# A change to a kernel

A Trainium2 kernel in Tile for eight cores. Each change is traced through the code before it is run; then its result is given, and at the end why.

## The inputs

From the reference program:

~~~python
D_MODEL = 1024
BATCH = 1
SEQ = 256
DEPTH = 1
HEAD_DIM = 64
N_FOX_HEADS = D_MODEL // 128
N_DIFF_HEADS = D_MODEL // 256
DIFF_V_DIM = 2 * HEAD_DIM
FOX_WIDTH = N_FOX_HEADS * HEAD_DIM
DIFF_QK_WIDTH = N_DIFF_HEADS * 2 * HEAD_DIM
DIFF_WIDTH = N_DIFF_HEADS * DIFF_V_DIM
MIX_WIDTH = FOX_WIDTH + DIFF_WIDTH
FOX_Q0 = 0
FOX_K0 = FOX_Q0 + FOX_WIDTH
FOX_V0 = FOX_K0 + FOX_WIDTH
FOX_F0 = FOX_V0 + FOX_WIDTH
DIFF_Q0 = FOX_F0 + N_FOX_HEADS
DIFF_K0 = DIFF_Q0 + DIFF_QK_WIDTH
DIFF_V0 = DIFF_K0 + DIFF_QK_WIDTH
IN_WIDTH = DIFF_V0 + DIFF_WIDTH
BLOCK_Q = 128
NUM_BUCKETS = 32
MAX_DISTANCE = 128
N_EXPERTS = 32
TOP_K = 4
D_FF = D_MODEL
SWIGLU_ALPHA = 1.702
SWIGLU_LIMIT = 7.0
MOE_BLOCK = 256
PLE_DIM = 256
NORM_EPS = 1e-6
NEG_INF = -1e30
kernel_name = 'hybrid_fox_diffattn_moe_ple'
_drawn_inputs = setup_float32
def setup_float32(seed: int = 0) -> dict:
    key = jax.random.key(0)
    ks = jax.random.split(key, 26)
    f32 = jnp.float32
    nrm = lambda k, shape, s: jax.random.normal(k, shape, f32) * s
    gain = lambda k, shape: 1.0 + 0.02 * jax.random.normal(k, shape, f32)
    return {
        'x': nrm(ks[0], (BATCH, SEQ, D_MODEL), 1.0),
        'p': nrm(ks[1], (DEPTH, BATCH, SEQ, PLE_DIM), 1.0),
        'rel_bias': nrm(ks[2], (NUM_BUCKETS, N_DIFF_HEADS), 0.3),
        'g_attn': gain(ks[3], (DEPTH, D_MODEL)),
        'w_in': nrm(ks[4], (DEPTH, D_MODEL, IN_WIDTH), D_MODEL ** -0.5),
        'b_f': 3.0 + 0.5 * jax.random.normal(ks[5], (DEPTH, N_FOX_HEADS), f32),
        'g_fox_q': gain(ks[6], (DEPTH, HEAD_DIM)),
        'g_fox_k': gain(ks[7], (DEPTH, HEAD_DIM)),
        'g_diff_q': gain(ks[8], (DEPTH, HEAD_DIM)),
        'g_diff_k': gain(ks[9], (DEPTH, HEAD_DIM)),
        'lambda_q1': nrm(ks[10], (DEPTH, HEAD_DIM), 0.1),
        'lambda_k1': nrm(ks[11], (DEPTH, HEAD_DIM), 0.1),
        'lambda_q2': nrm(ks[12], (DEPTH, HEAD_DIM), 0.1),
        'lambda_k2': nrm(ks[13], (DEPTH, HEAD_DIM), 0.1),
        'g_subln': gain(ks[14], (DEPTH, DIFF_V_DIM)),
        'w_out': nrm(ks[15], (DEPTH, MIX_WIDTH, D_MODEL), MIX_WIDTH ** -0.5),
        'g_mlp': gain(ks[16], (DEPTH, D_MODEL)),
        'w_router': nrm(ks[17], (DEPTH, D_MODEL, N_EXPERTS), D_MODEL ** -0.5),
        'b_router': nrm(ks[18], (DEPTH, N_EXPERTS), 0.01),
        'w1': nrm(ks[19], (DEPTH, N_EXPERTS, D_MODEL, 2 * D_FF), D_MODEL ** -0.5),
        'b1': nrm(ks[20], (DEPTH, N_EXPERTS, 2 * D_FF), 0.01),
        'w2': nrm(ks[21], (DEPTH, N_EXPERTS, D_FF, D_MODEL), D_FF ** -0.5),
        'b2': nrm(ks[22], (DEPTH, N_EXPERTS, D_MODEL), 0.01),
        'g_ple': gain(ks[23], (DEPTH, D_MODEL)),
        'w_ple_gate': nrm(ks[24], (DEPTH, D_MODEL, D_MODEL), D_MODEL ** -0.5),
        'w_ple_proj': nrm(ks[25], (DEPTH, PLE_DIM, D_MODEL), PLE_DIM ** -0.5),
    }
def setup_float32(seed=0):
    import zlib
    import numpy as np
    out = dict(_drawn_inputs(seed))
    spreads = {}
    factors = {'g_fox_q': 5.014,
     'g_fox_k': 5.149,
     'lambda_q1': 6.816,
     'g_subln': 2.746,
     'b1': 8.0,
     'b2': 8.0,
     'g_ple': 200.0,
     'b_router': 2.892}
    for name, (base, spread) in spreads.items():
        noise = np.random.default_rng([zlib.crc32(name.encode()), seed]).standard_normal(out[name].shape)
        drawn = base * np.exp(spread * noise) if base else spread * noise
        out[name] = __import__('jax').numpy.asarray(drawn.astype(out[name].dtype))
    for name, factor in factors.items():
        out[name] = (out[name] * factor).astype(out[name].dtype)
    return out
def setup_inputs():
    return {k: jnp.asarray(v).astype(jnp.bfloat16) for k, v in setup_float32(0).items()}
~~~

## The kernel

This version passes the check below.

~~~python
import math
import ml_dtypes
import numpy as np
import concourse.bass as bass
from concourse import mybir
BF = mybir.dt.bfloat16
F32 = mybir.dt.float32
I32 = mybir.dt.int32
ACT = mybir.ActivationFunctionType
ALU = mybir.AluOpType
AX = mybir.AxisListType
EX = ("core_a", "core_b", "hbm")
GROUPS = [list(range(8))]
NEG = -1e30
EPS = 1e-6
W_BUFS = 14
ORDER = mybir.DependencyInfo(mybir.DependencyClass.NoSync, mybir.DependencyReason.SCHED_ONLY)
def input_shard_spec():
    return {
        "w_out": (None, None, EX),
        "w_router": (None, EX, None),
        "w1": (None, EX, None, None),
        "b1": (None, EX, None),
        "w2": (None, EX, None, None),
        "b2": (None, EX, None),
    }
def _bucket(n):
    n = max(n, 0)
    if n < 16:
        return n
    nf = np.float32(max(n, 1))
    v = np.log(nf / np.float32(16)).astype(np.float32) / np.float32(math.log(128 / 16)) * np.float32(16)
    return min(16 + int(v), 31)
def _consts():
    i = np.arange(128)
    ident = np.eye(128)
    anti = np.eye(128)[::-1]
    mask = np.where(i[None, :] <= i[:, None], 0.0, NEG)
    su = (i[:, None] < i[None, :]).astype(np.float64)
    ones = np.ones((128, 128))
    iota = np.tile(np.arange(256)[None, :], (128, 1)).astype(np.float64)
    si = np.zeros((128, 2, 32))
    for a in range(2):
        for t in range(16):
            si[t::16, a, a * 16 + t] = 1.0
    blk = (i[:, None] % 32 == i[None, :] % 32).astype(np.float64)
    oh = np.zeros((128, 384))
    for m in range(383):
        n = 255 - m
        if n >= 0:
            oh[_bucket(n), m] = 1.0
        else:
            oh[32, m] = NEG
    pack = np.concatenate([ident, anti, mask, su, ones, iota, si.reshape(128, 64), blk], axis=1)
    own = np.zeros((8, 128, 2, 32))
    for c in range(8):
        for o in range(32):
            own[c, 16 * c + o % 16, o // 16, o] = 1.0
    return pack.astype(ml_dtypes.bfloat16), oh[:33].astype(ml_dtypes.bfloat16), own.reshape(8, 128, 64).astype(ml_dtypes.bfloat16)
def kernel(tc, ins, outs):
    nc = tc.nc
    V, A, T, G, SP = nc.vector, nc.scalar, nc.tensor, nc.gpsimd, nc.sync
    PSUM = bass.MemoryType.PSUM
    out = outs[0]
    x, p_in, w_in = ins["x"][0], ins["p"][0, 0], ins["w_in"][0]
    w_out, w_rt = ins["w_out"][0], ins["w_router"][0]
    w1, b1, w2, b2 = ins["w1"][0], ins["b1"][0], ins["w2"][0], ins["b2"][0]
    pack_np, oh_np, own_np = _consts()
    oh_d = nc.inline_tensor(oh_np, name="coh")
    pack_d = nc.inline_tensor(pack_np, name="cpack")
    own_d = nc.inline_tensor(own_np, name="cown")
    CW = pack_np.shape[1]
    A.preload_act_table_set("natural_log_exp_and_others")
    import contextlib
    st = contextlib.ExitStack()
    with st:
        cst = st.enter_context(tc.sbuf_pool(name="cst", bufs=1))
        wst = st.enter_context(tc.sbuf_pool(name="wst", bufs=W_BUFS))
        dr = st.enter_context(tc.tile_pool(name="dr", bufs=1, space=bass.MemoryType.DRAM))
        st.enter_context(tc.manual_schedule())
        ck = cst.tile([128, CW], BF, name="ck")
        x_sb = cst.tile([128, 2, 1024], BF, name="x_sb")
        PK = [cst.tile([128, 8, 98], F32, name=f"PK{a}") for a in range(2)]
        RS = [cst.tile([128, 1024], BF, name=f"RS{a}") for a in range(2)]
        own = cst.tile([128, 2, 32], BF, name="own")
        identf = cst.tile([128, 128], F32, name="identf")
        blkf = cst.tile([128, 128], F32, name="blkf")
        onesf = cst.tile([128, 128], F32, name="onesf")
        VT = cst.tile([128, 24], F32, name="VT")
        b1g = cst.tile([128, 32], F32, name="b1g")
        b1l = cst.tile([128, 32], F32, name="b1l")
        b2s = cst.tile([4, 1024], BF, name="b2s")
        pp = cst.tile([128, 256], BF, name="pp")
        br_t = cst.tile([128, 32], BF, name="br_t")
        epst = cst.tile([128, 1], F32, name="epst")
        pT = cst.tile([128, 2, 32], BF, name="pT")
        wpj = cst.tile([128, 2, 1024], BF, name="wpj")
        p_sb = cst.tile([32, 256], BF, name="p_sb")
        zer = cst.tile([128, 256], BF, name="zer")
        rt = cst.tile([128, 2], F32, name="rt")
        rt1 = cst.tile([128, 2], F32, name="rt1")
        swi = [[cst.tile([128, 4, 256], BF, name=f"{n}_{b}") for n in "gls"] for b in range(2)]
        ident = ck[:, 0:128]
        anti = ck[:, 128:256]
        maskc = ck[:, 256:384]
        su = ck[:, 384:512]
        ones = ck[:, 512:640]
        iota = ck[:, 640:896]
        si = ck[:, 896:960].rearrange("p (a o) -> p a o", a=2)
        blk = ck[:, 960:1088]
        def rsqrt(dst, src, tmp, scale):
            A.activation(tmp, src, ACT.Ln, bias=epst[:], scale=scale)
            A.activation(dst, tmp, ACT.Exp, scale=-0.5)
        with tc.sbuf_pool(name="at", bufs=1) as at:
            wi = at.tile([128, 8, 577], BF, name="wi")
            MX = [at.tile([128, 8, 2, 128], BF, name=f"MX{a}") for a in range(2)]
            mixT = [at.tile([128, 2, 128], BF, name=f"mixT{a}") for a in range(2)]
            pk = [at.tile([128, 98], F32, name=f"pk{a}") for a in range(2)]
            VA = at.tile([8, 128], BF, name="VA")
            VR = at.tile([8, 128], BF, name="VR")
            VL = at.tile([16, 128], BF, name="VL")
            rel = at.tile([33, 1], BF, name="rel")
            oht = at.tile([33, 384], BF, name="oht")
            oh = oht[:]
            bf_t = at.tile([128, 1], BF, name="bf_t")
            lams = at.tile([1, 4, 64], BF, name="lams")
            wo = at.tile([128, 8, 128], BF, name="wo")
            wr_b = at.tile([128, 32], BF, name="wr_b")
            BR = at.tile([32, 256], BF, name="BR")
            zz = at.tile([128, 512], BF, name="zz")
            UO = at.tile([128, 256], F32, name="UO")
            V.memset(VR[:], 1.25)
            V.memset(zz[:], 0.0)
            V.memset(rel[32:33, :], 1.0)
            V.memset(epst[:], EPS)
            V.memset(onesf[:], 1.0)
            V.memset(UO[:, 128:256], 1.0)
            bd = at.tile([128, 128], BF, name="bd")
            V.memset(bd[:], 0.0)
            for i in range(2):
                V.memset(bd[i * 64:(i + 1) * 64, i * 64:(i + 1) * 64], 1.0)
            for a in range(2):
                V.memset(pk[a][:, 97:98], 0.0)
            A.dma_start(out=ck[:, 0:128], in_=pack_d[:, 0:128])
            A.dma_start(out=VA[:], in_=ins["g_attn"][0].rearrange("(k p) -> k p", p=128))
            A.dma_start(out=oht[:], in_=oh_d[:, :])
            A.dma_start(out=ck[:, 128:], in_=pack_d[:, 128:])
            wsrc = w_in.rearrange("(k p) n -> p k n", p=128)
            for r, nm in enumerate(("g_diff_q", "g_diff_k", "g_fox_q", "g_fox_k")):
                G.dma_start(out=VR[r:r + 1, :].rearrange("o (h d) -> o h d", h=2), in_=ins[nm][:, :].unsqueeze(1).to_broadcast([1, 2, 64]))
            for i, lam_ in enumerate(("lambda_q1", "lambda_k1", "lambda_q2", "lambda_k2")):
                G.dma_start(out=lams[:, i, :], in_=ins[lam_][:, :])
            g_pid = G.partition_id()
            G.dma_start(out=wi[:, :, 576:577], in_=wsrc[:, :, bass.ds(g_pid + 1536, 1)])
            for a in range(2):
                SP.dma_start(out=x_sb[:, a, :], in_=x[a * 128:(a + 1) * 128, :])
            sp_pid = SP.partition_id()
            v_pid = V.partition_id()
            sp_d = sp_pid // 2
            SP.dma_start(out=rel[0:32, :], in_=ins["rel_bias"][:, bass.ds(sp_d, 1)])
            sp_h = sp_pid % 2
            cols = [
                (0, 128, sp_d * 128 + 1544),
                (128, 128, sp_d * 128 + 2056),
                (256, 64, sp_pid * 64),
                (320, 64, sp_pid * 64 + 512),
                (384, 64, sp_pid * 64 + 1024),
                (448, 64, sp_pid * 64 + 2568),
                (512, 64, sp_d * 128 + 2632 - sp_h * 64),
            ]
            def wload(cs):
                for o, wd, off in cs:
                    SP.dma_start(out=wi[:, :, o:o + wd], in_=wsrc[:, :, bass.ds(off, wd)])
            wload(cols[0:2])
            SP.dma_start(out=VR[4:5, 64:128], in_=ins["g_subln"][:, bass.ds(sp_h * 64, 64)])
            SP.dma_start(out=VR[5:6, :], in_=ins["g_mlp"][:, bass.ds(sp_pid * 128, 128)])
            SP.dma_start(out=bf_t[:], in_=ins["b_f"][0, bass.ds(sp_pid, 1)].partition_broadcast(128))
            wload(cols[2:])
            for hf in range(2):
                SP.dma_start(out=wo[hf * 64:(hf + 1) * 64, :, :], in_=w_out[hf * 512:(hf + 1) * 512, :].rearrange("(r i) n -> i r n", i=64))
            stream = []
            w1t, w2t = {}, {}
            def load(t, src):
                for o, i_ in zip(t, src):
                    stream.append(SP.dma_start(out=o, in_=i_))
            for e in range(4):
                s1 = w1[e].rearrange("(k p) n -> p k n", p=128)
                for j in range(4):
                    w1t[e, j] = t = wst.tile([128, 2, 2048], BF, name="wt")
                    hs = [(i, slice(n * 1024, (n + 1) * 1024)) for i in range(2) for n in range(2)]
                    load([t[:, i, n] for i, n in hs], [s1[:, 2 * j + i, n] for i, n in hs])
                if e == 3:
                    load([wpj[:, k, :] for k in range(2)], [ins["w_ple_proj"][0][k * 128:(k + 1) * 128, :] for k in range(2)])
                s2 = w2[e].rearrange("(k p) n -> p k n", p=128)
                for j in range(2):
                    w2t[e, j] = t = wst.tile([128, 4, 1024], BF, name="wt")
                    load([t[:, i, :] for i in range(4)], [s2[:, 4 * j + i, :] for i in range(4)])
            Wg = []
            for j in range(2):
                t = wst.tile([128, 4, 1024], BF, name="wt")
                load([t[:, i, :] for i in range(4)], [ins["w_ple_gate"][0][(4 * j + i) * 128:(4 * j + i + 1) * 128, :] for i in range(4)])
                Wg.append(t)
            for i in range(4, len(stream)):
                tc.add_manual_dep(stream[i].ins, stream[i - 4].ins.name,
                                  mybir.DependencyInfo(mybir.DependencyClass.Sync, mybir.DependencyReason.DATA),
                                  reason="throttle")
            ss = at.tile([128, 2], F32, name="ss")
            lnt = at.tile([128, 2], F32, name="lnt")
            rx = at.tile([128, 2], F32, name="rx")
            erow = at.tile([1, 256], BF, name="erow")
            rbrow = at.tile([1, 384], BF, name="rbrow")
            rb_d = dr.tile([1, 384], BF, name="rb_d")
            H = at.tile([128, 256], BF, name="H")
            xh = at.tile([128, 8, 256], BF, name="xh")
            xl = at.tile([128, 8, 256], BF, name="xl")
            xoc = at.tile([128, 2, 128], BF, name="xoc")
            v_sb = [at.tile([128, 192], BF, name=f"v{a}") for a in range(2)]
            fl = at.tile([128, 2], F32, name="fl")
            ga = at.tile([128, 8], F32, name="ga")
            bff = at.tile([128, 1], F32, name="bff")
            sq = [at.tile([128, 256], BF, name=f"sq{c}") for c in range(3)]
            rr = [at.tile([128, 256], F32, name=f"rr{c}") for c in range(3)]
            lf = at.tile([128, 2], F32, name="lf")
            fa = at.tile([128, 2], F32, name="fa")
            fqT = at.tile([65, 256], F32, name="fqT")
            fkT = at.tile([65, 256], F32, name="fkT")
            dqT = at.tile([128, 256], F32, name="dqT")
            dkT = at.tile([128, 256], F32, name="dkT")
            lamn = at.tile([128, 1], F32, name="lamn")
            gqf = at.tile([128, 1], F32, name="gqf")
            gqd = at.tile([128, 1], F32, name="gqd")
            gm = at.tile([128, 1], F32, name="gm")
            wr_f = at.tile([128, 32], F32, name="wr_f")
            lp = at.tile([1, 2, 64], F32, name="lp")
            ls = at.tile([1, 4], F32, name="ls")
            nm = [at.tile([128, 3], F32, name=f"nm{a}") for a in range(2)]
            sm = [at.tile([128, 3], F32, name=f"sm{a}") for a in range(2)]
            rs = [at.tile([128, 4], F32, name=f"rs{a}") for a in range(2)]
            E = [at.tile([128, 3, 128 * (a + 1)], BF, name=f"E{a}") for a in range(2)]
            eT = [[at.tile([128, a + 1, 128], BF, name=f"eT{a}{i}") for i in range(2)] for a in range(2)]
            mix = [at.tile([128, 128], F32, name=f"mix{a}") for a in range(2)]
            oj = at.tile([128, 128], F32, name="oj")
            so = at.tile([128, 3, 2], F32, name="so")
            with tc.tile_pool(name="ps1", bufs=1, space=PSUM) as ps1, \
                    tc.collective(replica_groups=GROUPS, shared_outs=[MX[0][:], MX[1][:]], sems=2) as cc:
                def bank():
                    return ps1.tile([128, 512], F32, name="bk", bufs=8)
                xt = [bank()[:].bitcast(BF).rearrange("p (k t) -> p k t", k=4) for _ in range(2)]
                tiny = bank()
                PT = [bank() for _ in range(3)]
                pb = [bank() for _ in range(2)]
                def warm(n):
                    for _ in range(n):
                        T.matmul(pb[1][:], zz[:, 0:128], zz[:], start=True, stop=True)
                warm(7)
                gps = tiny[:, 0:4].bitcast(BF)
                T.transpose(gps, VA[:], ident[0:8, 0:8])
                V.tensor_copy(ga[:], gps)
                V.tensor_copy(identf[:], ident)
                for k in range(8):
                    for a in range(2):
                        T.transpose(xt[k % 2][:, k // 2, a * 128:(a + 1) * 128], x_sb[:, a, k * 128:(k + 1) * 128], ident)
                rbp = tiny[0:1, 64:448]
                T.matmul(rbp, rel[:], oh, start=True, stop=True)
                warm(4)
                for k in range(8):
                    if k % 2:
                        V.tensor_scalar(xh[:, k, :], xt[1][:, k // 2, :], ga[:, k:k + 1], None, op0=ALU.mult)
                    else:
                        A.activation(xh[:, k, :], xt[0][:, k // 2, :], ACT.Copy, scale=ga[:, k:k + 1])
                V.tensor_copy(xoc[:], x_sb[:, :, bass.ds(v_pid * 128, 128)])
                V.tensor_copy(rbrow[:], rbp)
                for k in range(8):
                    V.scalar_tensor_tensor(xl[:, k, :], xt[k % 2][:, k // 2, :], ga[:, k:k + 1], xh[:, k, :], op0=ALU.mult, op1=ALU.subtract)
                G.memset(fqT[64:65, :], 1.0)
                G.dma_start(out=rb_d[:], in_=rbrow[:])
                G.dma_start(out=H[:], in_=_hankel(rb_d[:]))
                G.dma_start(out=wr_b[:], in_=w_rt[:, :])
                G.dma_start(out=VL[0:8, :], in_=ins["g_mlp"][0].rearrange("(k p) -> k p", p=128))
                G.dma_start(out=VL[8:16, :], in_=ins["g_ple"][0].rearrange("(k p) -> k p", p=128))
                G.dma_start(out=BR[:], in_=b1.rearrange("e (f n) -> (e f) n", n=256))
                G.dma_start(out=br_t[:], in_=ins["b_router"][0].partition_broadcast(128))
                G.dma_start(out=b2s[:], in_=b2[:, :])
                pv_ = p_in.rearrange("(a s t) d -> s a t d", a=2, s=8)
                for a in range(2):
                    G.dma_start(out=p_sb[a * 16:(a + 1) * 16, :], in_=pv_[bass.ds(g_pid, 1), a].rearrange("s t d -> (s t) d"))
                G.dma_start(out=own[:], in_=own_d[bass.ds(g_pid, 1), :, :].rearrange("o p f -> (o p) f").rearrange("p (a f) -> p a f", a=2))
                for a in range(2):
                    A.activation(x_sb[:, a, :], x_sb[:, a, :], ACT.Square, accum_out=ss[:, a:a + 1])
                G.memset(zer[:], 0.0)
                for b in range(2):
                    for t in swi[b]:
                        G.memset(t[:], 0.0)
                def chunk(c, i):
                    for k in range(8):
                        T.matmul(PT[c][:, 0:256], wi[:, k, c * 128:(c + 1) * 128], (xh, xl)[i][:, k, :], start=k == 0 and i == 0, stop=k == 7 and i == 1)
                def vproj(a):
                    for k in range(8):
                        T.matmul(pb[a][:, 0:192], xh[:, k, a * 128:(a + 1) * 128], wi[:, k, 384:576], start=k == 0, stop=k == 7)
                def fproj(a):
                    for k in range(8):
                        T.matmul(tiny[:, 400 + a:401 + a], xh[:, k, a * 128:(a + 1) * 128], wi[:, k, 576:577], start=k == 0, stop=k == 7)
                def square(c):
                    A.activation(sq[c][:], PT[c][:, 0:256], ACT.Square)
                def norm(c):
                    T.matmul(PT[c][:, 256:512], bd[:], sq[c][:], start=True, stop=False)
                    T.matmul(PT[c][:, 256:512], ones[0:1, :], erow[:], start=False, stop=True)
                    A.activation(rr[c][:], PT[c][:, 256:512], ACT.Ln, scale=1.0 / 64)
                    A.activation(rr[c][:], rr[c][:], ACT.Exp, scale=-0.5)
                chunk(0, 0)
                chunk(1, 0)
                for a in range(2):
                    T.transpose(tiny[0:1, 64 + a * 128:192 + a * 128], ss[:, a:a + 1], identf[:])
                rsqrt(rx[:], ss[:], lnt[:], 1.0 / 1024)
                chunk(0, 1)
                square(0)
                V.tensor_scalar(erow[:], tiny[0:1, 64:320], 64 * EPS / 1024, 64 * EPS * EPS, op0=ALU.mult, op1=ALU.add)
                chunk(1, 1)
                norm(0)
                square(1)
                vps = tiny[:, 8:12].bitcast(BF)
                T.transpose(vps, VR[:], ident[0:8, 0:8])
                V.tensor_copy(VT[:, 16:24], vps)
                V.scalar_tensor_tensor(gqd[:], VT[:, 16:17], 0.125, VT[:, 17:18], op0=ALU.mult, op1=ALU.mult)
                V.scalar_tensor_tensor(gqf[:], VT[:, 18:19], 0.125, VT[:, 19:20], op0=ALU.mult, op1=ALU.mult)
                V.tensor_tensor(lp[:], lams[:, 0::2, :], lams[:, 1::2, :], op=ALU.mult)
                V.tensor_reduce(ls[:, 0:2], lp[:], axis=AX.X, op=ALU.add)
                V.tensor_copy(bff[:], bf_t[:])
                chunk(2, 0)
                norm(1)
                A.activation(ls[:, 2:4], ls[:, 0:2], ACT.Exp)
                V.tensor_tensor(UO[:, 0:128], su, ident, op=ALU.add)
                V.scalar_tensor_tensor(dqT[:], PT[0][:, 0:256], gqd[:], rr[0][:], op0=ALU.mult, op1=ALU.mult)
                V.scalar_tensor_tensor(ls[:, 0:1], ls[:, 3:4], -0.2, ls[:, 2:3], op0=ALU.add, op1=ALU.subtract)
                for a in range(2):
                    fproj(a)
                for a in range(2):
                    V.tensor_scalar(fl[:, a:a + 1], tiny[:, 400 + a:401 + a], rx[:, a:a + 1], bff[:], op0=ALU.mult, op1=ALU.add)
                V.scalar_tensor_tensor(fa[:], fl[:], -1.0, fl[:], op0=ALU.mult, op1=ALU.min)
                A.activation(fa[:], fa[:], ACT.Exp)
                A.activation(fa[:], fa[:], ACT.Ln, bias=1.0)
                V.tensor_tensor(dkT[:], PT[1][:, 0:256], rr[1][:], op=ALU.mult)
                V.scalar_tensor_tensor(lf[:], fl[:], 0.0, fa[:], op0=ALU.min, op1=ALU.subtract)
                chunk(2, 1)
                square(2)
                vproj(0)
                T.matmul(tiny[:, 4:5], onesf[0:1, :], ls[:, 0:1], start=True, stop=True)
                V.tensor_copy(lamn[:], tiny[:, 4:5])
                cps = bank()[0:1, 0:256]
                T.matmul(cps, lf[:, 0:1], UO[:], start=True, stop=False)
                T.matmul(cps[:, 128:256], lf[:, 1:2], UO[:, 0:128], start=False, stop=True)
                SS = [[None] * 3 for _ in range(2)]
                def sdiff(a):
                    ke = 128 * (a + 1)
                    sl = slice(a * 128, (a + 1) * 128)
                    for j in range(2):
                        js = slice(j * 64, (j + 1) * 64)
                        SS[a][j] = s = bank()[:, 0:ke]
                        T.matmul(s, dqT[js, sl], dkT[js, 0:ke], start=True, stop=False)
                        T.matmul(s, anti, H[:, 256 - ke:256], start=False, stop=True)
                def sfox(a):
                    ke = 128 * (a + 1)
                    sl = slice(a * 128, (a + 1) * 128)
                    SS[a][2] = s = bank()[:, 0:ke]
                    T.matmul(s, fqT[:, sl], fkT[:, 0:ke], start=True, stop=False)
                    T.matmul(s[:, sl], ident, maskc, start=False, stop=True)
                def soft(a, i):
                    V.tensor_reduce(nm[a][:, i:i + 1], SS[a][i], axis=AX.X, op=ALU.max, negate=True)
                    A.activation(E[a][:, i, :], SS[a][i], ACT.Exp, bias=nm[a][:, i:i + 1], accum_out=sm[a][:, i:i + 1])
                def comb(a):
                    V.reciprocal(rs[a][:, 0:2], sm[a][:, 0:2])
                    V.scalar_tensor_tensor(rs[a][:, 3:4], rs[a][:, 1:2], lamn[:], sm[a][:, 0:1], op0=ALU.mult, op1=ALU.mult)
                    V.scalar_tensor_tensor(E[a][:, 0, :], E[a][:, 1, :], rs[a][:, 3:4], E[a][:, 0, :], op0=ALU.mult, op1=ALU.add)
                def ptr(a, i):
                    t = bank()[:].bitcast(BF)[:, 0:128 * (a + 1)].rearrange("p (b t) -> p b t", b=a + 1)
                    for b in range(a + 1):
                        T.transpose(t[:, b, :], E[a][:, (2, 0)[i], b * 128:(b + 1) * 128], ident)
                    (V.tensor_copy if i else A.copy)(eT[a][i][:], t)
                op = [None, None]
                def pv(a, i):
                    if op[a] is None:
                        op[a] = bank()
                    cs = (slice(0, 64), slice(64, 192))[i]
                    for b in range(a + 1):
                        T.matmul(op[a][:, cs], eT[a][i][:, b, :], v_sb[b][:, cs], start=b == 0, stop=b == a)
                def subln():
                    for a in range(2):
                        A.activation(oj[:], op[a][:, 64:192], ACT.Square, scale=rs[a][:, 0:1], accum_out=so[:, 0, a:a + 1])
                    rsqrt(so[:, 2, :], so[:, 0, :], so[:, 1, :], 1.0 / 128)
                    for a in range(2):
                        V.tensor_scalar(mix[a][:, 0:64], op[a][:, 0:64], rs[a][:, 2:3], None, op0=ALU.mult)
                    for a in range(2):
                        V.tensor_scalar(mix[a][:, 64:128], op[a][:, 64:128], rs[a][:, 0:1], so[:, 2, a:a + 1], op0=ALU.mult, op1=ALU.mult)
                def send(a):
                    mp = bank()[:, 0:128]
                    T.transpose(mp, mix[a][:], identf[:])
                    A.activation(mixT[a][:, 0, :], mp, ACT.Copy, scale=gm[:])
                    V.scalar_tensor_tensor(mixT[a][:, 1, :], mp, gm[:], mixT[a][:, 0, :], op0=ALU.mult, op1=ALU.subtract)
                    return cc.remote_dma_broadcast_einops(MX[a][:], mixT[a][:], remote_sem=cc.sems[a], repeat="R p a f -> S p R a f")
                norm(2)
                vproj(1)
                for a in range(2):
                    A.activation(v_sb[a][:], pb[a][:, 0:192], ACT.Copy, scale=rx[:, a:a + 1])
                V.tensor_scalar(fkT[64:65, :], cps, -1.0, None, op0=ALU.mult)
                sdiff(0)
                sdiff(1)
                V.scalar_tensor_tensor(fqT[0:64, :], PT[2][0:64, 0:256], gqf[0:64, :], rr[2][0:64, :], op0=ALU.mult, op1=ALU.mult)
                V.tensor_tensor(fkT[0:64, :], PT[2][64:128, 0:256], rr[2][64:128, :], op=ALU.mult)
                soft(0, 0)
                soft(0, 1)
                soft(1, 0)
                soft(1, 1)
                sfox(0)
                sfox(1)
                soft(0, 2)
                comb(0)
                soft(1, 2)
                comb(1)
                ptr(0, 1)
                ptr(1, 1)
                ptr(0, 0)
                ptr(1, 0)
                for a in range(2):
                    V.reciprocal(rs[a][:, 2:3], sm[a][:, 2:3])
                V.tensor_scalar(gm[:], VT[:, 20:21], 0.8, None, op0=ALU.mult)
                pv(0, 1)
                pv(1, 1)
                pv(0, 0)
                pv(1, 0)
                subln()
                inc0 = send(0)
                inc1 = send(1)
                V.tensor_copy(wr_f[:], wr_b[:])
                V.tensor_copy(blkf[:], blk)
                wz = bank()
                for _ in range(8):
                    T.matmul(wz[:], ident, ck[:, 0:512], start=True, stop=True)
                cc.wait_inc(cc.sems[0], inc0, acquire=[MX[0][:]])
                cc.wait_inc(cc.sems[1], inc1, acquire=[MX[1][:]])
            with tc.tile_pool(name="ps3", bufs=1, space=PSUM) as ps3, \
                    tc.collective(replica_groups=GROUPS, shared_outs=[PK[0][:], PK[1][:]], sems=2) as cc:
                hp, htp, lp_ = [[ps3.tile([128, n], F32, name=f"{nm}{a}") for a in range(2)] for nm, n in (("hp", 128), ("htp", 128), ("lp_", 32))]
                ho, hT, hj = [[at.tile([128, 128], F32, name=f"{nm}{a}") for a in range(2)] for nm in ("ho", "hT", "hj")]
                def hproj(a, rr_):
                    for r in rr_:
                        for i in range(2):
                            T.matmul(hp[a][:], MX[a][:, r, i, :], wo[:, r, :], start=r == 0 and i == 0, stop=r == 7 and i == 1)
                def hres(a):
                    V.tensor_tensor(ho[a][:], hp[a][:], xoc[:, a, :], op=ALU.add)
                    A.activation(hj[a][:], ho[a][:], ACT.Square, accum_out=pk[a][:, 96:97])
                    A.activation(pk[a][:, 0:64].bitcast(BF), ho[a][:], ACT.Copy)
                def htrans(a):
                    T.transpose(htp[a][:], ho[a][:], identf[:])
                    V.tensor_scalar(hT[a][:], htp[a][:], VT[:, 21:22], None, op0=ALU.mult)
                def logit(a):
                    T.matmul(lp_[a][:], hT[a][:], wr_f[:], start=True, stop=True)
                    V.tensor_copy(pk[a][:, 64:96], lp_[a][:])
                    return cc.remote_dma_broadcast_einops(PK[a][:], pk[a][:], remote_sem=cc.sems[a], repeat="R p f -> S p R f")
                hproj(0, range(8))
                hres(0)
                hproj(1, range(4))
                htrans(0)
                hproj(1, range(4, 8))
                incs = [logit(0)]
                hres(1)
                htrans(1)
                incs.append(logit(1))
                vls = ps3.tile([128, 16], BF, name="bps", bufs=1)
                T.transpose(vls[:], VL[:], ident[0:16, 0:16])
                V.tensor_copy(VT[:, 0:16], vls[:])
                ptp = ps3.tile([128, 2, 32], BF, name="bps", bufs=1)
                for k in range(2):
                    T.transpose(ptp[:, k, :], p_sb[:, k * 128:(k + 1) * 128], ident[0:32, 0:32])
                V.tensor_copy(pT[:], ptp[:])
                for dst, o in ((b1g, 0), (b1l, 1)):
                    bps = ps3.tile([128, 32], BF, name="bps", bufs=1)
                    T.transpose(bps[:], BR[:, o::2], ident[0:32, 0:32])
                    V.tensor_scalar(dst[:], bps[:], float(o), None, op0=ALU.add)
                wz = ps3.tile([128, 512], F32, name="wz")
                for _ in range(7):
                    T.matmul(wz[:], ident, ck[:, 0:512], start=True, stop=True)
                lg = cst.tile([128, 2, 33], F32, name="lg")
                for a in range(2):
                    cc.wait_inc(cc.sems[a], incs[a], acquire=[PK[a][:]])
                    V.tensor_reduce(lg[:, a, :], PK[a][:, :, 64:97].rearrange("p r e -> p e r"), axis=AX.X, op=ALU.add)
                    for _ in range((2, 4)[a]):
                        T.matmul(wz[:], ident, PK[a][:, 0:4, 0:64].bitcast(BF), start=True, stop=True)
        mo = st.enter_context(tc.sbuf_pool(name="mo", bufs=1))
        xm = mo.tile([128, 2, 8, 128], BF, name="xm")
        Sel = mo.tile([128, 2, 4, 256], BF, name="Sel")
        GST = mo.tile([128, 4, 3, 256], BF, name="GST")
        xgT = mo.tile([128, 8, 4, 256], BF, name="xgT")
        FIN = [xgT[0:32, 4 * h:4 * h + 4].rearrange("p k e n -> p (k e n)").rearrange("p (r g c) -> p r g c", r=8, g=2) for h in range(2)]
        mk = mo.tile([128, 2, 32], BF, name="mk")
        mkl = mo.tile([128, 2, 4], BF, name="mkl")
        gl = mo.tile([128, 2, 4], F32, name="gl")
        glb = mo.tile([128, 2, 4], BF, name="glb")
        gsl = mo.tile([128, 4, 3], F32, name="gsl")
        cn = mo.tile([1, 3], F32, name="cn")
        ci = mo.tile([1, 8], I32, name="ci")
        G.memset(gsl[:], 0.0)
        with tc.tile_pool(name="ps4", bufs=1, space=PSUM) as ps4:
            po = ps4.tile([128, 2, 4], F32, name="po")
            cnp = ps4.tile([1, 4], F32, name="cnp")
            l32, m8, nm1, lr, ex, gs = [[cst.tile([128, n], F32, name=f"{nm}{a}") for a in range(2)] for nm, n in
                                        (("l32", 32), ("m8", 8), ("nm1", 1), ("lr", 32), ("ex", 32), ("gs", 2))]
            pm = mo.tile([128, 2, 4], F32, name="pm")
            rsqrt(rt[:], lg[:, :, 32:33].rearrange("p a o -> p (a o)"), rt1[:], 1.0 / 1024)
            for a in range(2):
                V.scalar_tensor_tensor(l32[a][:], lg[:, a, 0:32], rt[:, a:a + 1], br_t[:], op0=ALU.mult, op1=ALU.add)
            for a in range(2):
                V.max(out=m8[a][:], in_=l32[a][:])
            for a in range(2):
                V.memset(m8[a][:, 4:8], -3.0e38)
            for a in range(2):
                V.match_replace(out=lr[a][:], in_to_replace=m8[a][:], in_values=l32[a][:], imm_value=-3.3e38)
            for a in range(2):
                V.tensor_scalar(mkl[:, a, :], lr[a][:, bass.ds(v_pid * 4, 4)], -3.2e38, None, op0=ALU.is_lt)
            A.activation(xm[:, 0], PK[0][:, :, 0:64].bitcast(BF), ACT.Copy, scale=rt[:, 0:1])
            for a in range(2):
                G.tensor_scalar(nm1[a][:], m8[a][:, 0:1], -1.0, None, op0=ALU.mult)
                A.activation(ex[a][:], l32[a][:], ACT.Exp, bias=nm1[a][:])
            A.preload_act_table_set("sigmoid_and_others")
            T.matmul(cnp[:], ones[:, 0:1], mkl[:, 0, :], start=True, stop=False)
            T.matmul(cnp[:], ones[:, 0:1], mkl[:, 1, :], start=False, stop=True)
            T.matmul(po[:, 0, :], su, mkl[:, 0, :], start=True, stop=True)
            T.matmul(po[:, 1, :], ones, mkl[:, 0, :], start=True, stop=False)
            T.matmul(po[:, 1, :], su, mkl[:, 1, :], start=False, stop=True)
            V.tensor_reduce(cn[:, 0:1], cnp[:], axis=AX.X, op=ALU.max)
            V.tensor_scalar(ci[:, 0:4], cnp[:], 64.0, None, op0=ALU.max)
            V.tensor_scalar(cn[:, 1:2], cn[:, 0:1], -192.0, 512.0, op0=ALU.add, op1=ALU.mult)
            V.tensor_scalar(cn[:, 2:3], cn[:, 0:1], -64.0, 512.0, op0=ALU.add, op1=ALU.mult)
            V.tensor_scalar(ci[:, 4:5], cn[:, 0:1], 64.0, None, op0=ALU.max)
            V.tensor_scalar(ci[:, 5:7], cn[:, 1:3], 64.0, 512.0, op0=ALU.max, op1=ALU.min)
            for a in range(2):
                V.scalar_tensor_tensor(pm[:, a, :], mkl[:, a, :], -1000.0, po[:, a, :], op0=ALU.mult, op1=ALU.add)
            V.tensor_scalar(pm[:], pm[:], 1000.0, None, op0=ALU.add)
            for e in range(4):
                for a in range(2):
                    (V if e < 2 else G).tensor_scalar(Sel[:, a, e, :], iota, pm[:, a, e:e + 1], None, op0=ALU.is_equal)
            V.tensor_scalar(xm[:, 1], PK[1][:, :, 0:64].bitcast(BF), rt[:, 1:2], None, op0=ALU.mult)
            def regs(eng, et):
                _, vs = nc.values_load_multi_w_load_instructions(
                    ci[0:1, 0:7], engines=[et], min_val=1, max_val=512,
                    skip_runtime_bounds_check_because="clamped above: counts lie in 1..256 and widths in 1..512")
                pats = [[(1, vs[e])] for e in range(4)] + [[(1, vs[4]), (256, 2)], [(1, vs[5])], [(1, vs[6])]]
                if eng is not T:
                    pats += [[(1, vs[e]), (256, 4)] for e in range(4)]
                rr = [eng.shape_register(i) for i in range(len(pats))]
                order = [4, 0, 1, 2, 3, 5, 6] + list(range(7, len(pats)))
                for i in range(0, len(order), 4):
                    eng.move_shape([rr[n] for n in order[i:i + 4]], [pats[n] for n in order[i:i + 4]])
                return rr
            wu2 = ps4.tile([128, 512], F32, name="wu2")
            for _ in range(5):
                T.matmul(wu2[:], ident, xm[:, 0, 0:4, :], start=True, stop=True)
            rT = regs(T, mybir.EngineType.PE)
            rV = regs(V, mybir.EngineType.DVE)
            rA = regs(A, mybir.EngineType.Activation)
            def gather(p, tile):
                es = slice(2 * p, 2 * p + 2)
                for k in range(8):
                    gp = tile()[:].rearrange("p (e n) -> p e n", e=2).shape_from_register
                    for a in range(2):
                        T.matmul(gp(rT[4]), xm[:, a, k, :], Sel[:, a, es, :].shape_from_register(rT[4]), start=a == 0, stop=a == 1)
                    if k % 2:
                        V.tensor_scalar(xgT[:, k, es, :].shape_from_register(rV[4]), gp(rV[4]), VT[:, k:k + 1], None, op0=ALU.mult)
                    else:
                        A.activation(xgT[:, k, es, :].shape_from_register(rA[4]), gp(rA[4]), ACT.Copy, scale=VT[:, k:k + 1])
            def gates():
                for a in range(2):
                    V.tensor_scalar(mk[:, a, :], lr[a][:], -3.2e38, None, op0=ALU.is_lt)
                for a in range(2):
                    V.scalar_tensor_tensor(ex[a][:], ex[a][:], 1.0, mk[:, a, :], op0=ALU.mult, op1=ALU.mult, accum_out=gs[a][:, 0:1])
                for a in range(2):
                    V.reciprocal(gs[a][:, 1:2], gs[a][:, 0:1])
                for a in range(2):
                    V.tensor_scalar(gl[:, a, :], ex[a][:, bass.ds(v_pid * 4, 4)], gs[a][:, 1:2], None, op0=ALU.mult)
                V.tensor_copy(glb[:], gl[:])
            gather(0, lambda: ps4.tile([128, 512], F32, name="gp", bufs=4))
        fin = mo.tile([128, 256], BF, name="fin")
        hb = [mo.tile([128, 8, 256], BF, name=f"hb{i}") for i in range(2)]
        oes = [mo.tile([128, 5, 512], BF, name=f"oe{i}") for i in range(2)]
        glT = mo.tile([4, 2, 128], BF, name="glT")
        ysend = [oes[0][:, 2 * a:2 * a + 2, :].rearrange("p c n -> p (c n)") for a in range(2)]
        nh = mo.tile([128, 1], F32, name="nh")
        G.memset(nh[:], -0.5)
        with contextlib.ExitStack() as st2:
            ps5 = st2.enter_context(tc.tile_pool(name="ps5", bufs=1, space=PSUM))
            cc_a2a = contextlib.ExitStack()
            cc = cc_a2a.enter_context(tc.collective(replica_groups=GROUPS, shared_outs=[RS[0][:], RS[1][:]], sems=2))
            y = [[ps5.tile([128, 512], F32, name=f"y{a}{c}") for c in range(2)] for a in range(2)]
            def scratch():
                return ps5.tile([128, 512], F32, name="po2", bufs=2)
            def unit(e, f):
                pg = ps5.tile([128, 512], F32, name="pgl", bufs=2)[:].rearrange("p (o n) -> p o n", o=2)
                for o in range(2):
                    for k in range(8):
                        T.matmul(pg[:, o, :].shape_from_register(rT[e]), w1t[e, k // 2][:, k % 2, 256 * f + o:256 * f + 256:2],
                                 xgT[:, k, e, :].shape_from_register(rT[e]), start=k == 0, stop=k == 7)
                g_, l_, s_ = swi[f // 4]
                i, c = f % 4, e * 8 + f
                if f % 2:
                    for o, d_, b_ in ((0, g_, b1g), (1, l_, b1l)):
                        A.activation(d_[:, i, :].shape_from_register(rA[e]), pg[:, o, :].shape_from_register(rA[e]), ACT.Identity, bias=b_[:, c:c + 1])
                else:
                    for o, d_, b_ in ((0, g_, b1g), (1, l_, b1l)):
                        V.tensor_scalar(d_[:, i, :].shape_from_register(rV[e]), pg[:, o, :].shape_from_register(rV[e]), b_[:, c:c + 1], None, op0=ALU.add)
            def clamp(e, h):
                g_, l_ = [t[:].shape_from_register(rV[7 + e]) for t in swi[h][0:2]]
                V.tensor_scalar(g_, g_, 7.0, None, op0=ALU.min)
                V.tensor_scalar(l_, l_, 8.0, -6.0, op0=ALU.min, op1=ALU.max)
            def sigm(e, h):
                A.activation(swi[h][2][:].shape_from_register(rA[7 + e]), swi[h][0][:].shape_from_register(rA[7 + e]), ACT.Sigmoid, scale=1.702)
            def prod(e, h, step):
                g_, l_, s_ = swi[h]
                for eng, w in ((V, slice(0, 64)), (V if h else G, slice(64, 256))):
                    if step != 1:
                        eng.tensor_tensor(l_[:, :, w], l_[:, :, w], g_[:, :, w], op=ALU.mult)
                    if step != 0:
                        eng.tensor_tensor(hb[e % 2][:, 4 * h:4 * h + 4, w], l_[:, :, w], s_[:, :, w], op=ALU.mult)
            def second(e):
                oe, hbT = oes[e % 2], hb[e % 2]
                ps_ = [scratch()] + [ps5.tile([128, 512], F32, name="pgl", bufs=2) for _ in range(2)] + [scratch() for _ in range(2)]
                def late(f, w, r, o, cs=(0, 1)):
                    for c in cs:
                        T.matmul(ps_[2 * w - 1 + c][:].shape_from_register(rT[r]), hbT[:, f, o:o + 128],
                                 w2t[e, f // 4][:, f % 4, c * 512:(c + 1) * 512].shape_from_register(rT[r]), start=f == 0, stop=f == 7)
                for f in range(8):
                    for c in range(2):
                        T.matmul(ps_[0][c * 64:(c + 1) * 64, :], hbT[:, f, 0:64], w2t[e, f // 4][:, f % 4, c * 512:(c + 1) * 512],
                                 start=f == 0, stop=f == 7, tile_position=(0, c * 64))
                A.activation(oe[:, 0, :], ps_[0][:], ACT.Copy, scale=gsl[:, e, 0:1])
                for w, r, o in ((1, 6, 64), (2, 5, 128)):
                    for c in range(2):
                        for f in range(8):
                            late(f, w, r, o, (c,))
                for w, r in ((1, 6), (2, 5)):
                    for c in range(2):
                        i = 2 * w - 1 + c
                        V.tensor_scalar(oe[:, i, :].shape_from_register(rV[r]), ps_[i][:].shape_from_register(rV[r]), gsl[:, e, w:w + 1], None, op0=ALU.mult)
            def scatter(e):
                oe = oes[e % 2]
                tas = [slice(a * 128, (a + 1) * 128) for a in range(2)]
                def one(a):
                    for c in range(2):
                        h = slice(c * 64, (c + 1) * 64)
                        T.matmul(y[a][c][:], GST[h, e, 0, tas[a]], oe[h, 0, :], start=e == 0, stop=e == 3)
                def rest(a):
                    for w, r in ((1, 6), (2, 5)):
                        for c in range(2):
                            T.matmul(y[a][c][:].shape_from_register(rT[r]), GST[:, e, w, tas[a]], oe[:, 2 * w - 1 + c, :].shape_from_register(rT[r]), start=False, stop=False)
                for step in (rest, one) if e == 3 else (one, rest):
                    for a in range(2):
                        step(a)
            def setup(e):
                t = scratch()
                gt = t[:].bitcast(BF)[:, 0:768].rearrange("p (w t) -> p w t", w=3)
                gq = t[:, 400:403]
                for a in range(2):
                    ta = slice(a * 128, (a + 1) * 128)
                    for c in range(2):
                        T.transpose(gt[c * 64:(c + 1) * 64, 0, ta], Sel[:, a, e, 0:64], ident, **({"tile_position": (0, 64)} if c else {}))
                    for w, o in ((1, 64), (2, 128)):
                        T.transpose(gt[:, w, ta], Sel[:, a, e, o:o + 128], ident)
                for c in range(2):
                    for a in range(2):
                        T.matmul(gq[c * 64:(c + 1) * 64, 0:1], Sel[:, a, e, 0:64], glb[:, a, e:e + 1], start=a == 0, stop=a == 1, tile_position=(0, c * 64))
                for w, o in ((1, 64), (2, 128)):
                    for a in range(2):
                        T.matmul(gq[:, w:w + 1], Sel[:, a, e, o:o + 128], glb[:, a, e:e + 1], start=a == 0, stop=a == 1)
                A.copy(GST[:, e], gt)
                V.tensor_copy(gsl[:, e, 0:2], gq[:, 0:2])
                V.tensor_copy(gsl[64:128, e, 2:3], gq[64:128, 2:3])
            for e in range(4):
                for f in range(8):
                    unit(e, f)
                    if f == 0 and e == 0:
                        gates()
                    if f == 1 and e:
                        scatter(e - 1)
                        if e == 2:
                            for a in range(2):
                                for c in range(2):
                                    T.matmul(y[a][c][:], glT[:, a, :], b2s[:, c * 512:(c + 1) * 512], start=False, stop=False)
                    if f == 4:
                        clamp(e, 0)
                        prod(e, 0, 0)
                    if f == 5:
                        sigm(e, 0)
                    if f == 6:
                        prod(e, 0, 1)
                clamp(e, 1)
                sigm(e, 1)
                prod(e, 1, 2)
                setup(e)
                if e == 0:
                    nb = []
                    def alt():
                        nb.append(0)
                        return scratch() if len(nb) % 2 else ps5.tile([128, 512], F32, name="pgl", bufs=2)
                    gather(1, alt)
                    glp = scratch()[0:4, 0:256].rearrange("p (a t) -> p a t", a=2)
                    for a in range(2):
                        T.transpose(glp[:, a, :], gl[:, a, :], identf[:])
                    V.tensor_copy(glT[:], glp)
                second(e)
            scatter(3)
            incs = []
            for a in range(2):
                V.tensor_copy(ysend[a][:, 0:512], y[a][0][:])
                A.copy(ysend[a][:, 512:1024], y[a][1][:])
                incs.append(cc.remote_dma_broadcast_einops(RS[a][:], ysend[a], remote_sem=cc.sems[a], rearrange="R (S t) d -> S (R t) d"))
            ppp = scratch()[:, 0:256]
            for g in range(4):
                for k in range(2):
                    T.matmul(ppp[g * 32:(g + 1) * 32, :], pT[:, k, :], wpj[:, k, g * 256:(g + 1) * 256], start=k == 0, stop=k == 1, tile_position=(0, g * 32))
            V.tensor_copy(pp[:], ppp)
            h2T = [scratch()[:, 0:128].rearrange("p (i t) -> p i t", i=4) for _ in range(2)]
            h2p, zp = [ps5.tile([128, 512], F32, name="pgl", bufs=2) for _ in range(2)]
            h2p = h2p[:, 0:256]
            def warm(n):
                for _ in range(n):
                    T.matmul(zp[:], ident, xm[:, 0, 0:4, :], start=True, stop=True)
            warm(3)
            def tsum(a, lhs, rhs, last):
                for j in range(8):
                    T.matmul(h2T[j // 4][:, j % 4, :], lhs(j), rhs, start=False, stop=last and j % 4 == 3)
            def rsum(a, lhs, rhs, last):
                for g in range(4):
                    T.matmul(h2p[g * 32:(g + 1) * 32, :], lhs, rhs(g), start=False, stop=last, tile_position=(0, g * 32))
            def hrow(a, j, n):
                return PK[a][:, j:j + n, 0:64].bitcast(BF)
            for t in h2T + [h2p]:
                w = 128 if t is not h2p else 256
                T.matmul(t, zer[:, 0:128], zer[:, 0:w], start=True, stop=False)
            for a in range(2):
                tsum(a, lambda j: hrow(a, j, 1), own[:, a, :], False)
                rsum(a, own[:, a, :], lambda g: hrow(a, 2 * g, 2), False)
            warm(4)
            for a in range(2):
                cc.wait_inc(cc.sems[a], incs[a], acquire=[RS[a][:]])
                tsum(a, lambda j: RS[a][:, j * 128:(j + 1) * 128], si[:, a, :], a == 1)
                rsum(a, si[:, a, :], lambda g: RS[a][:, g * 256:(g + 1) * 256], a == 1)
            cc_a2a.close()
            cc = st2.enter_context(tc.collective(replica_groups=GROUPS, shared_outs=FIN, sems=2))
            hnT = mo.tile([128, 8, 32], BF, name="hnT")
            sj = mo.tile([128, 256], F32, name="sj")
            s2 = mo.tile([128, 3], F32, name="s2")
            zs = mo.tile([128, 256], BF, name="zs")
            zp = zp[:, 0:256]
            def gate(k):
                for g in range(4):
                    T.matmul(zp[g * 32:(g + 1) * 32, :], hnT[:, k, :], Wg[k // 4][:, k % 4, g * 256:(g + 1) * 256], start=k == 0, stop=k == 7, tile_position=(0, g * 32))
            for c in range(2):
                V.tensor_tensor(hnT[:, 4 * c:4 * c + 4, :], h2T[c], VT[:, 8 + 4 * c:12 + 4 * c].unsqueeze(2).to_broadcast([128, 4, 32]), op=ALU.mult)
            A.activation(sj[:], h2p, ACT.Square, accum_out=s2[:, 0:1])
            ssp = y[0][0][:, 0:1]
            for k in range(8):
                gate(k)
                if k == 1:
                    T.matmul(ssp, blkf[:], s2[:, 0:1], start=True, stop=True)
            V.tensor_scalar(s2[:, 1:2], ssp, 1.0 / 1024, EPS, op0=ALU.mult, op1=ALU.add)
            G.tensor_tensor(s2[:, 2:3], s2[:, 1:2], nh[:], op=ALU.pow)
            A.activation(zs[:], zp, ACT.Sigmoid, scale=s2[:, 2:3])
            V.tensor_tensor(zs[:], zs[:], pp[:], op=ALU.mult)
            V.tensor_tensor(fin[:], h2p, zs[:], op=ALU.add)
            incs = [cc.remote_dma_broadcast_einops(FIN[h], fin[64 * h:64 * h + 64, :], remote_sem=cc.sems[h], repeat="R (g o) c -> S o R g c", sizes={"g": 2, "o": 32}) for h in range(2)]
            for h in range(2):
                cc.wait_inc(cc.sems[h], incs[h], acquire=[FIN[h]])
        ov = out[0].rearrange("(a r t) d -> a t r d", a=2, r=8)
        for h in range(2):
            for a, eng in enumerate((SP, A)):
                eng.dma_start(out=ov[a][:, :, h * 512:(h + 1) * 512], in_=FIN[h][a * 16:(a + 1) * 16].rearrange("p r g c -> p r (g c)"))
def _hankel(src):
    return bass.AP(src.tensor, src.offset, [[1, 128], [1, 256]])
~~~

## The check

Each version is built for the chip and then run in the instruction-level simulator with its race detector on. The run must end, and the outputs must be finite and agree with the reference within bounds. A version can fail by a data race, a semaphore race, a deadlock, NaN or inf, wrong values, a read of memory that it has not written, or a refusal by the build. The simulator fills memory that was never written with NaN and refuses most reads of bytes that still belong to an earlier tile. Tile gives a tile its slot at its first write; tiles of one tag take their slots in the order in which the code first writes them, while other ready work may be reordered; a deadlock over slots is found when the kernel is built.

## Change 1, to the kernel above

~~~diff
--- before.py
+++ after.py
@@ -177,7 +177,7 @@
             SP.dma_start(out=bf_t[:], in_=ins["b_f"][0, bass.ds(sp_pid, 1)].partition_broadcast(128))
             wload(cols[2:])
             for hf in range(2):
-                SP.dma_start(out=wo[hf * 64:(hf + 1) * 64, :, :], in_=w_out[hf * 512:(hf + 1) * 512, :].rearrange("(r i) n -> i r n", i=64))
+                SP.dma_start(out=wo[:].rearrange("(R h q) r n -> h R q (r n)", h=2, q=8)[hf], in_=w_out[hf * 512:(hf + 1) * 512, :].rearrange("(R q r) n -> R q (r n)", q=8, r=8))
             stream = []
             w1t, w2t = {}, {}
             def load(t, src):
@@ -201,7 +201,7 @@
                 load([t[:, i, :] for i in range(4)], [ins["w_ple_gate"][0][(4 * j + i) * 128:(4 * j + i + 1) * 128, :] for i in range(4)])
                 Wg.append(t)
             for i in range(4, len(stream)):
-                tc.add_manual_dep(stream[i].ins, stream[i - 4].ins.name,
+                tc.add_manual_dep(stream[i].ins, stream[i - (3 if i >= len(stream) - 6 else 4)].ins.name,
                                   mybir.DependencyInfo(mybir.DependencyClass.Sync, mybir.DependencyReason.DATA),
                                   reason="throttle")
             ss = at.tile([128, 2], F32, name="ss")
@@ -396,7 +396,7 @@
                     T.transpose(mp, mix[a][:], identf[:])
                     A.activation(mixT[a][:, 0, :], mp, ACT.Copy, scale=gm[:])
                     V.scalar_tensor_tensor(mixT[a][:, 1, :], mp, gm[:], mixT[a][:, 0, :], op0=ALU.mult, op1=ALU.subtract)
-                    return cc.remote_dma_broadcast_einops(MX[a][:], mixT[a][:], remote_sem=cc.sems[a], repeat="R p a f -> S p R a f")
+                    return cc.remote_dma_broadcast_einops(MX[a][:], mixT[a][:], remote_sem=cc.sems[a], repeat="R (m r) a f -> S (R m) r a f", sizes={"m": 16, "r": 8})
                 norm(2)
                 vproj(1)
                 for a in range(2):
@@ -645,14 +645,19 @@
                 def one(a):
                     for c in range(2):
                         h = slice(c * 64, (c + 1) * 64)
-                        T.matmul(y[a][c][:], GST[h, e, 0, tas[a]], oe[h, 0, :], start=e == 0, stop=e == 3)
+                        T.matmul(y[a][c][:], GST[h, e, 0, tas[a]], oe[h, 0, :], start=e == 0, stop=False)
                 def rest(a):
                     for w, r in ((1, 6), (2, 5)):
                         for c in range(2):
-                            T.matmul(y[a][c][:].shape_from_register(rT[r]), GST[:, e, w, tas[a]], oe[:, 2 * w - 1 + c, :].shape_from_register(rT[r]), start=False, stop=False)
-                for step in (rest, one) if e == 3 else (one, rest):
-                    for a in range(2):
-                        step(a)
+                            T.matmul(y[a][c][:].shape_from_register(rT[r]), GST[:, e, w, tas[a]], oe[:, 2 * w - 1 + c, :].shape_from_register(rT[r]), start=False, stop=e == 3 and w == 2)
+                if e == 3:
+                    for a in range(2):
+                        one(a)
+                        rest(a)
+                else:
+                    for step in (one, rest):
+                        for a in range(2):
+                            step(a)
             def setup(e):
                 t = scratch()
                 gt = t[:].bitcast(BF)[:, 0:768].rearrange("p (w t) -> p w t", w=3)
~~~

### Trace

1. The diff, hunk by hunk.
 - Hunk 1 changes how the two SP loads fill `wo` ([128, 8, 128] BF, SBUF) from `w_out` (local shard [1024, 128]).
 - Hunk 2 makes the last six loads in `stream` wait on index i-3 instead of i-4.
 - Hunk 3 changes the layout in which `mixT[a]` lands in `MX[a]` (semaphores `cc.sems[a]`).
 - Hunk 4 moves the `stop` flag of the four `y` banks to `rest`, at e == 3 and w == 2.
 - Hunk 4 also changes the e == 3 issue order to one(0), rest(0), one(1), rest(1).

2. Hunk 1, indices. The view `"(R h q) r n -> h R q (r n)", h=2, q=8` gives R = 128/16 = 8, so the partition is 16R + 8h + q. The source `"(R q r) n -> R q (r n)"` gives row 64R + 8q + r inside the half.
 - First element, hf=0, R=0, q=0: partition 0 takes rows 0..7.
 - Middle, hf=1, R=3, q=5: partition 48+8+5 = 61 takes rows 512+192+40 = 744..751.
 - Last, hf=1, R=7, q=7: partition 127 takes rows 1016..1023.
 Each partition is named once over the two loads and each row is read once. Both sides have shape [8, 8, 1024], so every byte of `wo` has a writer.

3. Hunk 3 must use the same permutation. `"R (m r) a f -> S (R m) r a f"` with m=16, r=8 puts sender R's `mixT` partition 8m + r at `MX` partition 16R + m, second index r. With m = 8h + q the source partition is 64h + 8q + r.
 - Partition 61, r=2: R=3, m=13, source partition 13*8+2 = 106, which is diff column 42 of core 3.
 - Under the old layout that value met `wo` partition 106, index 3, which is `w_out` row 512+3*64+42 = 746.
 - Under the new one `wo[61, 2]` holds row 744+2 = 746.
 - First: `MX` partition 0, r=0 is core 0's column 0, row 0. Last: partition 127, r=7 is core 7's column 127, row 1023.
 `hproj` contracts `MX[a][:, r, i, :]` with `wo[:, r, :]` over partitions and sums r = 0..7 and i = 0..1. The same 2048 products are added in another order.

4. Do the senders overlap or leave holes in `MX`? Sender R writes partitions 16R..16R+15, each with 8*2*128 elements, or 4096 bytes, the whole row of `MX[a]`. Eight senders tile 128 partitions. `RS` already lands with a `(R t)` partition group of 16, and `FIN` already splits a source partition group `(g o)` into a destination partition and a free index, so both parts of the new pattern are forms the helper accepts. `inc0` and `inc1` come from the calls and go to `cc.wait_inc(cc.sems[0], inc0, acquire=[MX[0][:]])` and its twin, so a changed increment count would travel with the return value. `hproj` is after both waits.

5. Is the `wo` destination addressable? For one hf its dimensions are R with a step of 16 partitions, q with a step of one partition, then 1024 contiguous elements. R and q cannot merge, because eight steps of q reach 8 and not 16. The Trainium skill's DMA Bandwidth & Descriptors page warns that an SBUF DMA pattern whose non-leading dimension steps whole partitions builds and runs, yet on silicon takes the partition from dim 0 only. Read literally as a DGE pattern, q = 1..7 would land 2 KiB to 14 KiB further along partition 16R + 8hf, and `wo` partitions with q > 0 would stay unwritten. That would be a read of NaN or of foreign bytes in `hproj`. The page states this for the chip's descriptor generator. The printed lines do not show how `dma_start` lowers this view, or whether it splits it over R, and do not show whether the simulator uses flat indexing. As plain tensor indexing the view is correct. This place stays the main risk.

6. Order around `wo`: one tile, two writes on disjoint partitions, read only by `hproj`; Tile places the waits from tile access. `at` keeps the same tile sizes, so space is unchanged.

7. Hunk 2 by count. Each expert appends 16 + 8 = 24 loads, so four give 96; `wpj` adds 2 and the gate 8, total 106. The altered indices are 100..105: 100 waits on 97 (the second `wpj` load is appended inside expert 3, so 97 is a `w2` piece), 103 on 100, 105 on 102. Each edge points to an earlier load on the same SP queue. Can this close a cycle with slots? There are 26 `wt` tiles over 14 slots; the last two reuse slots freed by earlier experts' tiles, and neither those readers nor load i-3 depends on load i. The edge only narrows the window from four to three.

8. Hunk 4. At e == 3 bank `y[0][0]` now gets `one` over 512 columns, then `rest` w=1 and w=2 through `rT[6]` and `rT[5]`, and `stop=True` falls on w=2. Is a stop over only `vs[5]` columns (64 to 512) a fault for the full-width read `V.tensor_copy(ysend[a][:, 0:512], y[a][0][:])`? The skill's PSUM page says that `last_mm` has no observable effect, and that writes without `first_mm` add where the bit is set. All 512 columns got their bits from `one(0)` with `start=e == 0`. The passing `tsum` also stops on one 32-column piece of a 128-column tile that is then read whole. On the chip, no column depends on the flag.

9. Is any term dropped or doubled? For each a, `one` gives 2 matmuls and `rest` gives 4, as before. `start` remains at e == 0 only. The bias matmuls at e == 2 keep `stop=False`. The `one` halves use rows 0..63 for c=0 and 64..127 for c=1, into different banks, so two row tiles do not share a bank.

10. May the copy of `y[0]` run while `one(1)` and `rest(1)` run? `y[0]` and `y[1]` are separate full-bank tiles. `ysend` lies in `oes[0]`, while scatter(3) reads `oes[1]`; the last readers of `oes[0]`, in scatter(2), precede it and are tracked. No bank or byte is shared.

11. Weighing. The paired layouts of `wo` and `MX` agree at first, middle and last index; the throttle edges point backwards; the stop flag carries no data. The riskiest access is the `wo` destination of step 5, where the page's warning would give unwritten reads if the simulator follows the descriptor generator. The line that supports it is the view itself, which names each partition once and matches the source shape [8, 8, 1024]. The forecast leans to a pass, with that doubt left open.

Verdict before the run: it passes the check (chance of passing: 62 in 100).

### Result

The version read memory that it had not written, or went out of bounds.

~~~text
concourse.bass_interp.WorkerFailure: Worker process crashed during simulation: 1 (exit code 1), 2 (exit code 1), 3 (exit code 1), 4 (exit code 1), 5 (exit code 1), 6 (exit code 1), 7 (exit code 1), 8 (exit code 1)
Worker 1 raised ValueError: wo_151: access pattern [[16384, 8], [1, 8192]] at element offset 0, with 2-byte elements, spans bytes [0, 16384) of each partition, counted from the tensor's first byte there, but the tensor's bytes there are [0, 2048). On trn2 a run past the end does not wrap into the next partition: it lands on whatever is allocated after the tensor in the same one. Keep the access inside the tensor, or allocate one tensor that covers the whole range
(The other workers' errors are in this exception's `raised`, and on stderr.)
~~~

## Trying a fix

Step 5 found this. In `[[16384, 8], [1, 8192]]`, 16384 is the 16-partition step of R; q and `(r n)` folded into 8 * 1024 = 8192 elements, 16384 bytes, against `wo`'s 2048 per partition. Each R needs its own load, with q leading.

~~~diff
--- before.py
+++ after.py
@@ -178,5 +178,6 @@
             wload(cols[2:])
             for hf in range(2):
-                SP.dma_start(out=wo[:].rearrange("(R h q) r n -> h R q (r n)", h=2, q=8)[hf], in_=w_out[hf * 512:(hf + 1) * 512, :].rearrange("(R q r) n -> R q (r n)", q=8, r=8))
+                for b in range(8):
+                    SP.dma_start(out=wo[b * 16 + hf * 8:b * 16 + hf * 8 + 8, :, :], in_=w_out[hf * 512 + b * 64:hf * 512 + (b + 1) * 64, :].rearrange("(q r) n -> q r n", r=8))
             stream = []
             w1t, w2t = {}, {}
~~~

Sixteen loads of eight consecutive partitions cover all 128, each row staying inside its 2048 bytes, and the row pairing with `MX` is kept. Fourteen more SP loads add waits but no space. The main doubt is a second fault hidden so far: the send reads `mixT` partition 8m + r with r as an inner index. `FIN` also splits a source partition group, so a pass is somewhat likelier. Chance of passing: 64 in 100.

The patched version passed the check.

The run confirms the sixteen loads, and with them the send's split of `mixT`, in the simulator; the patched version was not run on a chip. The patch cures the fault and keeps every hunk's aim, giving up only the two large loads. "Each R needs its own load" is too strong: a layout that gives each half consecutive partitions would do. No run tested the throttle or `stop` hunks alone.

## Why change 1 failed

The rule stands in the Trainium skill's DMA page: an SBUF-side DMA pattern takes its partition from dim 0 only. Before the change, `wo[hf * 64:(hf + 1) * 64, :, :]` kept one partition dim first, with r and n inside the row.

On a chip the data would go wrong too: the page measured such patterns landing in unrelated SBUF bytes. Here 14 KiB past `wo` would be overwritten in 16 partitions, leaving the other 112 unwritten (not run).

The trace in hindsight. Step 5 reached the fault and let it go. It quoted the page's warning and worked out the landing places, then wrote that the printed lines "do not show how `dma_start` lowers this view" and "As plain tensor indexing the view is correct." Flat indexing was assumed to be a live possibility, though the page excludes it for a plain DMA. The page's one exemption, a destination walked through a shape register, is absent from the line. Step 5 checked only that R and q cannot merge; q merges with `(r n)`, as the shape [128, 8, 128] shows.

Step 2's "every byte of `wo` has a writer" is false: only partitions 16R and 16R + 8 get bytes inside `wo`. Its examples at partitions 61 and 127 are false too, since those partitions receive nothing, and so step 3's claims that `wo[61, 2]` holds row 746, that partition 127 meets row 1023 and that the same 2048 products are added are false for the failing version. Step 6's "two writes on disjoint partitions" overlooks that each also runs past `wo`. Step 11 counted the view as support for itself.

The layout match in step 3 holds as arithmetic, and the patched version uses it unchanged. Step 4's reading of the helper is borne out in the simulator. The patched version also keeps the throttle and `stop` hunks of steps 7 to 9 and passes.

To carry over. When the SBUF side of a plain DMA (`dma_start`) is rearranged so that partitions are split over two dims, write out each step in elements: unless the destination is walked through a shape register, any dim after dim 0 that steps one or more whole rows runs along the same partition past the tensor. Keep one partition dim first, by putting the permutation on the DRAM side or by issuing one DMA for each block of partitions.
